# A change to a kernel

A Trainium2 kernel in raw Bass. Each change is traced through the code before it is run; then its result is given, and at the end why.

## The inputs

From the reference program:

~~~python
D_MODEL = 2048
BATCH = 1
SEQ = 256
DEPTH = 2
HEAD_DIM = 64
DIFF_HEADS = 8
DIFF_QK = 2 * DIFF_HEADS * HEAD_DIM
DIFF_V_DIM = 2 * HEAD_DIM
DIFF_V = DIFF_HEADS * DIFF_V_DIM
Q_BLOCK = 128
SWA_Q_HEADS = 16
SWA_KV_HEADS = 2
SWA_GROUP = SWA_Q_HEADS // SWA_KV_HEADS
SWA_WINDOW = 128
SWA_BLOCK = 128
SWA_Q = SWA_Q_HEADS * HEAD_DIM
SWA_KV = SWA_KV_HEADS * HEAD_DIM
EVEN_SPLITS = [DIFF_QK, DIFF_QK, DIFF_V, SWA_Q, SWA_KV, SWA_KV]
EVEN_IN = sum(EVEN_SPLITS)
MIX_WIDTH = DIFF_V + SWA_Q
LRU_WIDTH = D_MODEL
LRU_BLOCKS = 8
LRU_BLOCK_DIM = LRU_WIDTH // LRU_BLOCKS
CONV_WIDTH = 4
LRU_C = 8.0
D_FF = 4 * D_MODEL
N_EVEN = (DEPTH + 1) // 2
N_ODD = DEPTH // 2
EPS = 1e-6
DEPTH_2 = 1
ATTN_WIDTH = D_MODEL // 2
SSM_WIDTH = D_MODEL - ATTN_WIDTH
HEAD_DIM_2 = 128
N_HEADS = ATTN_WIDTH // HEAD_DIM_2
ROT_DIM = HEAD_DIM_2 // 4
ROPE_THETA = 500000.0
DILATED_PATTERNS = ((128, 1), (512, 4), (2048, 16))
ATT_BLOCK = 128
SSM_GROUP = 16
SSM_STATE = 64
DT_MIN = 1e-3
def setup_inputs(seed=0):
    out = dict(first_inputs(seed))
    for name, value in second_inputs(seed + 1).items():
        if name != "x":
            out[name + "_2"] = value
    return out
def setup_inputs(seed=0):
    import zlib
    import numpy as np
    out = dict(_drawn_inputs(seed))
    spreads = {}
    factors = {'even_sinks': 3.428,
     'odd_gate_b': 8.0,
     'norm1_g_2': 8.0,
     'a_re_2': 64.0,
     'a_im_2': 57.04,
     'log_dt_2': 64.0,
     'b_re_2': 64.0,
     'b_im_2': 64.0,
     'c_re_2': 64.0,
     'c_im_2': 64.0,
     'b_glu_2': 28.19,
     'norm2_g_2': 7.657,
     'final_g_2': 7.766}
    for name, (base, spread) in spreads.items():
        noise = np.random.default_rng([zlib.crc32(name.encode()), seed]).standard_normal(out[name].shape)
        drawn = base * np.exp(spread * noise) if base else spread * noise
        out[name] = __import__('jax').numpy.asarray(drawn.astype(out[name].dtype))
    for name, factor in factors.items():
        out[name] = (out[name] * factor).astype(out[name].dtype)
    return out
~~~

## The kernel

This version passes the check below. Parts that the changes do not touch are left out, as marked.

~~~python
from collections import namedtuple
from contextlib import ExitStack, contextmanager
import math
import numpy as np
import concourse.bass as bass
from concourse import mybir
F32 = mybir.dt.float32
F32R = mybir.dt.float32r
ALU = mybir.AluOpType
ACT = mybir.ActivationFunctionType
AX_X = mybir.AxisListType.X
P = 128
SEQ = 256
M = SEQ // P
D = 2048
# ... lines 16 to 26 left out
HALF = SEQ // 2
# ... lines 28 to 31 left out
C_ARE, C_AIM, C_LDT = 256, 288, 320
# ... lines 33 to 36 left out
SEMAPHORES = {
    "loaded": "x, the identity and the first parameters are in SBUF (16 a DMA)",
    "params_loaded": "the other parameters are in SBUF (16 a DMA)",
    "masks_loaded": "the dilated attention's mask and counts are in SBUF",
# ... lines 41 to 51 left out
    "params_turned": "the parameters are turned in PSUM",
    "col_ready": "the turned parameters, and exp(log dt), are in SBUF",
    "hi_ready": "scalar: the hi part of a unit is written",
    "lo_ready": "vector: the lo part of a unit is written, its slot of the ring is free",
    "unit_used": "tensor: the products with a unit are done, its hi and lo slots are free",
    "half_used": "tensor: the products of a chunk's first token tile are done",
    "half_free_act": "scalar has read a chunk's first token tile out of PSUM",
    "half_free_dve": "vector has read a chunk's first token tile out of PSUM",
    "psum_free_act": "scalar has read a chunk out of its PSUM pair",
    "psum_free_dve": "vector has read a chunk out of its PSUM pair",
    "staged": "vector: a chunk is staged for its turn (squared, gelu or rotary applied)",
# ... lines 63 to 65 left out
    "squared": "scalar: sums of squares of a chunk are written, tmp is free",
    "tot_ready": "vector: the tokens' sums of squares are added up",
    "root_ready": "scalar: root of the mean square + eps",
    "rs_ready": "vector: its reciprocal, the stage's rms factors",
    "gain_ready": "tensor: a chunk of a gain is spread over the partitions",
    "x_ready": "vector: a chunk of the residual stream is up to date",
    "acc_zero": "gpsimd: acc is zero for an MLP's sums",
    "gained": "vector: a chunk of x times the final gain is in acc",
    "out_ready_dve": "vector: the first half of the features of a token tile is normed",
# ... lines 75 to 79 left out
    "scores_ready": "tensor: an item's scores are in PSUM",
    "biased": "vector: they are scaled, masked, and their maximum is taken; their banks are free",
    "exp_ready": "scalar: exp and its sums",
# ... lines 83 to 86 left out
    "mixed_out": "scalar: and in acc",
    "mix_ready": "vector: a mixer's whole output is in acc",
    "head_factors": "vector: 1 / rms of each head's output",
    "normed": "gpsimd: the heads' outputs are normed",
    "conv_begun": "scalar: the convolution's first tap and its bias",
    "conv_done": "vector: the other taps",
    "lam_abs": "vector: -|lru lambda|",
    "c_lru_ready": "vector: -8 softplus(-lambda)",
    "gated": "gpsimd: input gate times xc of a part",
    "gate_free": "scalar: a gate of a part is out of PSUM",
    "lru_exp": "scalar: a and tanh(log a) of a part",
    "lru_square": "scalar: a^2",
    "lru_ratio": "vector: a^2 - 1",
    "lru_root": "scalar: sqrt(1 - a^2)",
    "lru_scanned": "vector: the scan of a part",
    "lru_z": "vector: the scan times the y branch",
    "b_raw_loaded": "S5's B is in SBUF",
    "s5_dt": "scalar: exp(log dt)",
    "s5_asked": "gpsimd: the arguments of S5's exp and sin, and |lambda|^2",
    "s5_given": "scalar: their exp and sin",
    "s5_recip": "vector: 1 / |lambda|^2",
    "c_loaded": "a group's C is in SBUF (64 a group)",
    "b_padded": "gpsimd: a group's B and a B at their places among zeros",
    "b_turned": "tensor: these and C are turned in PSUM",
    "b_copied": "scalar: the turned B and a B are in SBUF",
    "c_copied": "scalar: the turned C is in SBUF",
    "c_scaled": "gpsimd: and C a",
    "k0_ready": "tensor: C B of a group is in PSUM",
    "k0_copied": "scalar: and in SBUF",
    "rot_made": "gpsimd: a group's rotations exp(2 i theta k)",
    "b_stored": "a group's B is in the scratch in DRAM",
    "c_stored": "a group's C is",
    "rot_stored": "a group's rotations are",
    "b_zeroed": "gpsimd: b_w is zero",
    "b_loaded": "a group's B is back in SBUF (64 a group)",
    "cw_loaded": "a group's C is (16 a group)",
    "rot_loaded0": "an even group's rotations are (16 a group)",
# ... lines 124 to 133 stand in the diff
    "y_scaled": "vector: the argument of its gelu's sigmoid",
    "y_sigmoid": "scalar: the sigmoid",
    "y_gelu": "vector: gelu of a part of y",
    "y_hi": "scalar: the hi part of two tiles of it",
    "y_lo": "vector: the lo part",
    "gate_ready": "scalar: the glu's gate of two tiles",
    "z_ready": "vector: times gelu(y)",
    "z_hi": "scalar: the hi part of two tiles of that",
    "z_lo": "vector: the lo part",
    "d_scores": "tensor: scores of an item of the dilated attention",
    "d_biased": "vector: scaled, masked, and their maximum; the bank is free",
    "d_exp": "scalar: exp",
    "d_probs": "vector: times the counts, summed, 1 / sum",
    "d_scaled": "scalar: times 1 / sum",
    "d_turned": "tensor: turned in PSUM",
    "d_copied": "vector: copied to SBUF",
    "d_mixed": "tensor: the product with v, features on the partitions",
    "d_hi": "scalar: its hi part",
    "d_lo": "vector: its lo part, the bank is free",
    "act_step": "scalar: one instruction's output is there for its next",
    "dve_step": "the same for vector",
    "pool_step": "the same for gpsimd",
}
N_LOADS, N_PARAM_LOADS = 15, 12
Lead = namedtuple("Lead", "kind gain_row gain_col parts x_hi x_lo")
Pending = namedtuple("Pending", "kind ps to width")
class Tally:
    def __init__(self):
        self.n, self.turn, self.stride, self.evacuated_by = {}, None, {}, None
    def add(self, name, k=1):
        self.n[name] = self.n.get(name, 0) + k
        return self.at(name)
    def any(self, name, back=0):
        return self.n.get(name, 0) > back
    def at(self, name, back=0):
# ... lines 169 to 172 left out
        before = dict(self.n)
# ... lines 174 to 180 left out
def build(nc, i, out):
# ... lines 182 to 192 left out
    with ExitStack() as ctx:
# ... lines 194 to 202 left out
        xres, acc = at("xres", 128, [M, D]), at("acc", 144, [M, D])
        stg, tmp = at("stg", 160, [M, CH]), at("tmp", 164, [M, CH])
# ... lines 205 to 209 left out
        subg = at("subg", 174, [P])
# ... lines 211 to 216 left out
        v_swa, k_swa = at("v_swa", 189, [M, P]), at("k_swa", 190, [2, SEQ])
        prow = at("prow", 190, [3, P])
        qk0, v0 = at("qk0", 96, [24, SEQ]), at("v0", 120, [M, 1024])
# ... lines 220 to 223 left out
        qk2, v2, u2 = at("qk2", 96, [16, SEQ]), at("v2", 112, [M, 1024]), at("u2", 120, [8, SEQ])
# ... lines 225 to 233 left out
        t_1, t_2, g_re, g_im = (at(n, 152 + 2 * j, [4, HALF]) for j, n in enumerate(("t_1", "t_2", "g_re", "g_im")))
        b_w, c_w = at("b_w", 177, [4, 4, P]), at("c_w", 185, [5, P])
        states = [at("h_re", 187.5, [4, HALF]), at("h_im", 189.5, [4, HALF])]
# ... lines 237 to 239 left out
        pair = [ctx.enter_context(nc.psum_tensor(f"pair{k}", [P, M, CH], F32)) for k in range(2)]
# ... lines 241 to 246 left out
        sems = {name: ctx.enter_context(nc.semaphore(name)) for name in SEMAPHORES}
        SS, SSX, TOT, ROOT, RPOST, RS, LAM = 0, 8, 16, 18, 20, 22, 24
        LAMS, MAXN, SUMS, RSUM, ESINK, SUB = 26, 32, 36, 40, 48, 64
        eps_col, nsink, unused = stat[:, 127:128], stat[:, 128:144], stat[:, 144:145]
        def st(a, n=1):
            return stat[:, a:a + n]
        decay2 = stat[:, 160:160 + SSM_TILES]
        BU, Y_LAST, GLU, OUT_SSM, OUT_ATT = 13, 61, 64, 72, 88
        ITEMS = [(pr, m) for pr in range(4) for m in range(M)]
        GELU_PARTS = ((0, 4), (4, 6), (6, 8))
        def s5_step(slot, after):
            g, r = divmod(slot - BU - after, 6)
            return g if r == 0 and 0 <= g < 8 else None
# ... lines 260 to 262 left out
        def pairs(ap):
            return ap.rearrange("p k (two n) -> p k n two", two=2)
        def natural(ap):
            return ap.rearrange("p k (n two) -> p k n two", two=2)
# ... lines 267 to 269 left out
        def attention_items(kind):
            return ([(pr, m) for pr in range(8) for m in range(M)], 1 if kind == "diff" else 2,
                    64 if kind == "window" else P)
        class Program:
            TURNED = ("copy", "relu2", "gelu", "rope", "up", "kv")
            BY = {"kv": "psum_free_act", "copy": "psum_free_act", "relu2": "psum_free_act", "gelu": "psum_free_act",
                  "rope": "psum_free_act", "tokens": "psum_free_act", "silu": "psum_free_act",
                  "up": "psum_free_dve", "add": "psum_free_dve", "set": "psum_free_dve", "into": "psum_free_dve"}
            STAGED = {"kv": "psum_free_act", "copy": "psum_free_act", "up": "psum_free_dve",
# ... lines 279 to 286 left out
            def nothing(self, *_, **__):
                pass
            setup = chunk = drain = attention = gates = s5_params = glu = final = mix_at = prepare = nothing
            def turn_slot(self, prev, units):
                return (4 if prev.kind in ("gelu", "rope") else min(3, units - 2)) if prev else -1
            HALF = {"psum_free_act": "half_free_act", "psum_free_dve": "half_free_dve"}
# ... lines 293 to 295 left out
        class Sync(Program):
            def setup(self):
# ... lines 298 to 318 left out
                for dst, src in (
# ... lines 320 to 325 left out
                    (subg[:], i["even_subln_g"].partition_broadcast(P)),
# ... lines 327 to 395 left out
            def load_rotation(self, g):
                if g >= 2:
                    self.eng.wait_ge(sems["rot_used"], g - 1)
                self.eng.dma_start(rots[g % 2][:].rearrange("p a b c -> p (a b c)"), scratch_r[g]
                                   ).then_inc(sems[f"rot_loaded{g % 2}"], 16)
            def mix_at(self, slot):
# ... lines 402 to 413 left out
                g = s5_step(slot, 12)
                if g is not None and g < 7:
                    self.load_b(g + 1)
                g = s5_step(slot, 16)
                if g is not None and g < 6:
                    self.load_rotation(g + 2)
                g = s5_step(slot, 18)
# ... lines 421 to 430 left out
            def final(self):
                for m in range(M):
                    for half, who in enumerate(("out_ready_dve", "out_ready_act")):
                        self.eng.wait_ge(sems[who], self.T.add(who))
                        cols = slice(half * D // 2, (half + 1) * D // 2)
                        self.eng.dma_start(out_v[:, m, cols], acc[:, m, cols]).then_inc(sems["stored"], 16)
                self.eng.wait_ge(sems["stored"], 16 * 2 * M)
        class Scalar(Program):
# ... lines 439 to 462 left out
            def evac(self, kind, ps, m, dst=None, width=CH):
# ... lines 464 to 468 left out
                if by == "psum_free_act":
# ... lines 470 to 477 left out
                    if kind == "kv":
                        for c, to in ((0, stg[:, m, 0:P]), (P, v_swa[:, m])):
                            nc.scalar.activation(to, ps[:, m, c:c + P], ACT.Copy, scale=st(RS + m))
                        for c in range(2):
                            a = nc.scalar.activation(stg[:, m, P + 64 * c:P + 64 * c + 64],
                                                     ps[:, m, 64 - 64 * c:128 - 64 * c], ACT.Copy, scale=st(RS + m))
                    else:
                        to = stg[:, m, 0:width] if dst is None else dst[:, m]
                        a = nc.scalar.activation(to, ps[:, m, 0:width], func, scale=st(RS + m))
# ... lines 487 to 501 left out
            def square_sums(self, n, final=False):
# ... lines 503 to 506 left out
                src, sums = (xres, SSX) if final else (acc, SS)
                for m in range(M):
                    a = nc.scalar.activation(tmp[:, m], src[:, m, n * CH:(n + 1) * CH], ACT.Square,
                                             accum_out=st(sums + 4 * m + n))
                a.then_inc(sems["squared"], 1)
                self.T.add("squared")
            def split(self, to):
# ... lines 514 to 523 left out
                elif to[0] in ("lru", "halves"):
                    pass
# ... lines 526 to 592 left out
            def root(self, width):
                self.eng.wait_ge(sems["tot_ready"], self.T.add("tot_ready"))
                ins = nc.scalar.activation(st(ROOT, M), st(TOT, M), ACT.Sqrt, scale=1.0 / width, bias=eps_col)
                ins.then_inc(sems["root_ready"], 1)
                self.T.add("root_ready")
            def part(self, lead, n):
# ... lines 599 to 616 left out
                if kind in ("first", "post", "plain"):
                    if T.any("squared"):
                        self.eng.wait_ge(sems["squared"], T.at("squared"))
                    for m in range(M):
                        a = nc.scalar.activation(tmp[:, m], xres[:, m, n * CH:(n + 1) * CH], ACT.Square,
                                                 accum_out=st(SSX + 4 * m + n))
# ... lines 623 to 667 left out
            def attention(self, kind):
                T = self.T
                items, heads, per = attention_items(kind)
                if kind == "diff":
                    self.eng.wait_ge(sems["lam_dot"], T.add("lam_dot"))
                    nc.scalar.activation(st(LAMS, 2), st(LAMS, 2), ACT.Exp).then_inc(sems["lam_exp"], 1)
                    T.add("lam_exp")
                def out_of_psum(k):
                    pr, m = items[k]
                    self.eng.wait_ge(sems["mixed"], T.add("mixed"))
                    c = pr * P
                    if kind == "diff":
                        nc.scalar.activation((stg, tmp)[m][:].rearrange("p m n -> p (m n)")[:, c:c + P],
                                             pair[0][:, k % 2, 0:P], ACT.Square, accum_out=st(SUB + 8 * m + pr))
                        a = nc.scalar.activation(acc[:, m, c:c + P], pair[0][:, k % 2, 0:P], ACT.Copy)
                    else:
                        c += 1024 if kind == "window" else 0
                        for s in range(2):
                            a = nc.scalar.activation(acc[:, m, c + s * per:c + (s + 1) * per],
                                                     pair[0][:, k % 2, s * per:(s + 1) * per], ACT.Copy,
                                                     scale=st(RSUM + 2 * (k % 4) + s))
                    a.then_inc(sems["mixed_out"], 1)
                    T.add("mixed_out")
                for k, (pr, m) in enumerate(items):
                    self.eng.wait_ge(sems["biased"], T.add("biased"))
                    keys = (m + 1) * P
                    b, q = k % 2, 2 * (k % 2)
                    for s in range(2):
                        sc = scores[:, b, s, 0:keys]
                        a = nc.scalar.activation(sc, sc, ACT.Exp, bias=st(MAXN + q + s),
                                                 accum_out=st(SUMS + q + s))
                    if kind == "window":
                        for s in range(2):
                            a = nc.scalar.activation(st(ESINK + q + s), sink[:, 2 * pr + s:2 * pr + s + 1], ACT.Exp,
                                                     bias=st(MAXN + q + s))
                    a.then_inc(sems["exp_ready"], 1)
                    T.add("exp_ready")
                    if k >= 2:
                        out_of_psum(k - 2)
                out_of_psum(len(items) - 2)
                out_of_psum(len(items) - 1)
                if kind == "diff":
                    self.eng.wait_ge(sems["mixed_out"], T.at("mixed_out"))
                    a = nc.scalar.activation(st(SUB, 16), st(SUB, 16), ACT.Sqrt, scale=1.0 / P, bias=eps_col)
                    a.then_inc(sems["root_ready"], 1)
                    T.add("root_ready")
# ... lines 714 to 743 left out
            def mix_at(self, slot):
# ... lines 745 to 752 left out
                if slot == 62:
                    self.eng.wait_ge(sems["h_ready"], 8)
# ... lines 755 to 817 left out
            def item_exp(self, k):
                keys, b, q = (ITEMS[k][1] + 1) * P, k % 2, 2 * (k % 2)
                self.eng.wait_ge(sems["d_biased"], k + 1)
                for s in range(2):
                    sc = scores[:, b, s, 0:keys]
                    a = nc.scalar.activation(sc, sc, ACT.Exp, bias=st(MAXN + q + s))
                a.then_inc(sems["d_exp"], 1)
            def item_scale(self, k):
                keys, b, r = (ITEMS[k][1] + 1) * P, k % 2, RSUM + 2 * (k % 4)
                self.eng.wait_ge(sems["d_probs"], k + 1)
                for s in range(2):
                    pb = probs[:, b, s, 0:keys]
                    a = nc.scalar.activation(pb, pb, ACT.Copy, scale=st(r + s))
# ... lines 831 to 837 left out
            def final(self):
                self.root(D)
                self.eng.wait_ge(sems["rs_ready"], self.T.add("rs_ready"))
                for m in range(M):
                    y = acc[:, m, D // 2:D]
                    nc.scalar.activation(y, y, ACT.Copy, scale=st(RS + m)).then_inc(sems["out_ready_act"], 1)
        class Vector(Program):
            ungained = None
            def setup(self):
                v = self.eng
                v.wait_ge(sems["loaded"], 16 * N_LOADS)
                for g in range(2):
                    a = nc.vector.tensor_copy(prow[64:96, 2, 64 * g:64 * g + 64],
                                              log_dt[64:96, g:g + 1].to_broadcast([32, 64]))
# ... lines 852 to 859 left out
            def conv(self):
# ... lines 861 to 865 left out
                nc.vector.tensor_tensor(lo[:, r], raw[:, slot], hi[:, r].bitcast(F32),
                                        ALU.subtract).then_inc(sems["lo_ready"], 1)
                T.add("unit")
            def evac(self, kind, ps, m, dst=None, width=CH):
# ... lines 870 to 891 left out
                if m == 0:
                    if kind == "up":
# ... lines 894 to 899 left out
                if kind == "up":
                    a = nc.vector.scalar_tensor_tensor(stg[:, m], ps[:, m], st(RS + m), stg[:, m], ALU.mult, ALU.mult)
# ... lines 902 to 911 left out
            def rope(self):
# ... lines 913 to 915 left out
                q = tmp[:].rearrange("p m n -> p (m n)")[:, 0:512].rearrange("p (a m h d) -> p a m h d", a=4, m=M, h=4)
                for a, (xx, t) in enumerate(((x1, K_COS), (x2, K_SIN), (x2, K_COS), (x1, K_SIN))):
                    for m in range(M):
                        c = small[:, t + 16 * m:t + 16 * m + 16].unsqueeze(1).to_broadcast([P, 4, 16])
# ... lines 920 to 922 left out
                for m in range(M):
                    nc.vector.tensor_tensor(x1[:, m], q[:, 0, m], q[:, 1, m], ALU.subtract)
# ... lines 925 to 927 left out
            def split(self, to):
# ... lines 929 to 940 left out
                if to[0] == "halves":
                    self.eng.wait_ge(sems["turned"], T.at("turned"))
                    a = nc.vector.tensor_copy(to[1].rearrange("p k (two n) -> p k two n", two=2),
                                              turn_ps[:].rearrange("p k (n two) -> p k two n", two=2))
# ... lines 945 to 947 left out
                else:
                    self.eng.wait_ge(sems["split_hi"], T.add("split_hi"))
                    a = nc.vector.tensor_tensor(to[1], turn_ps[:], to[0].bitcast(F32), ALU.subtract)
# ... lines 951 to 967 left out
            def split_conv(self, t0):
                T = self.T
                self.eng.wait_ge(sems["split_hi"], T.add("split_hi"))
                nc.vector.tensor_tensor(ht_l[:, t0:t0 + 4], conv_o[:], ht_h[:, t0:t0 + 4].bitcast(F32),
                                        ALU.subtract).then_inc(sems["split_done"], 1)
# ... lines 973 to 1041 left out
            def norm_factor(self, sums, dst, tell=None):
                T = self.T
                nc.vector.tensor_reduce(st(TOT, M), st(sums, 8).rearrange("p (m n) -> p m n", m=M), AX_X,
# ... lines 1045 to 1047 left out
                ins = nc.vector.reciprocal(st(dst, M), st(ROOT, M))
# ... lines 1049 to 1054 left out
            def residual(self, n):
                T, cols = self.T, slice(n * CH, (n + 1) * CH)
                self.eng.wait_ge(sems["gain_ready"], T.add("gain_ready"))
                for m in range(M):
                    ins = nc.vector.scalar_tensor_tensor(acc[:, m, cols], acc[:, m, cols], st(RPOST + m),
# ... lines 1060 to 1062 left out
                ins = nc.vector.tensor_tensor(xres[:, :, cols], xres[:, :, cols], acc[:, :, cols], ALU.add)
                ins.then_inc(sems["x_ready"], 1)
                T.add("x_ready")
            def lo_part(self, lead, n):
# ... lines 1067 to 1069 left out
                for half in range(2):
                    self.eng.wait_ge(sems["split_hi"], T.add("split_hi"))
                    t = 4 * n + 2 * half
                    if c0 is None:
                        a = nc.vector.tensor_tensor(tl[:, t:t + 2], src[:, 2 * half:2 * half + 2],
                                                    th[:, t:t + 2].bitcast(F32), ALU.subtract)
                    else:
                        for k in range(2):
                            c = c0 + t + k
                            a = nc.vector.scalar_tensor_tensor(tl[:, t + k], src[:, 2 * half + k], col[:, c:c + 1],
                                                               th[:, t + k].bitcast(F32), ALU.mult, ALU.subtract)
# ... lines 1081 to 1132 left out
            def attention(self, kind):
                T = self.T
                items, heads, per = attention_items(kind)
                if kind == "diff":
# ... lines 1137 to 1141 left out
                    ins = nc.vector.tensor_reduce(st(LAMS, 2), probs[:, 0, :, 0:64], AX_X, ALU.add)
# ... lines 1143 to 1145 left out
                    nc.vector.scalar_tensor_tensor(st(LAM), st(LAMS + 1), -LAMBDA_INIT, st(LAMS), ALU.add, ALU.subtract)
                    ins = nc.vector.tensor_scalar(subg[:], subg[:], 1.0 - LAMBDA_INIT, None, ALU.mult)
# ... lines 1148 to 1153 left out
                which = {"diff": 0, "window": 1}[kind]
                def bias(k):
# ... lines 1156 to 1161 left out
                    nc.vector.scalar_tensor_tensor(
                        scores[:, b, :, 0:keys], score_ps[b][:, :, 0:keys], scale,
                        mk.unsqueeze(1).to_broadcast([P, 2, keys]), ALU.mult, ALU.add).then_inc(sems["dve_step"], 1)
                    self.eng.wait_ge(sems["dve_step"], T.add("dve_step"))
                    a = nc.vector.tensor_reduce(st(MAXN + q, 2), scores[:, b, :, 0:keys], AX_X, ALU.max, negate=True)
                    if kind == "window":
                        a.then_inc(sems["dve_step"], 1)
                        self.eng.wait_ge(sems["dve_step"], T.add("dve_step"))
                        a = nc.vector.tensor_tensor(st(MAXN + q, 2), st(MAXN + q, 2), nsink[:, 2 * pr:2 * pr + 2],
# ... lines 1171 to 1173 left out
                def normalise(k):
# ... lines 1175 to 1178 left out
                    if kind == "diff":
                        nc.vector.reciprocal(st(r, 2), st(SUMS + q, 2)).then_inc(sems["dve_step"], 1)
                        self.eng.wait_ge(sems["dve_step"], T.add("dve_step"))
                        nc.vector.tensor_scalar(pb[:, 0], sc[:, 0], st(r), None, ALU.mult)
                        nc.vector.tensor_tensor(st(r + 1), st(r + 1), st(LAM), ALU.mult).then_inc(sems["dve_step"], 1)
                        self.eng.wait_ge(sems["dve_step"], T.add("dve_step"))
                        a = nc.vector.scalar_tensor_tensor(pb[:, 0], sc[:, 1], st(r + 1), pb[:, 0], ALU.mult, ALU.add)
                    elif kind == "window":
                        nc.vector.tensor_tensor(st(SUMS + q, 2), st(SUMS + q, 2), st(ESINK + q, 2),
                                                ALU.add).then_inc(sems["dve_step"], 1)
                        self.eng.wait_ge(sems["dve_step"], T.add("dve_step"))
                        a = nc.vector.reciprocal(st(r, 2), st(SUMS + q, 2))
# ... lines 1191 to 1213 left out
                if kind == "diff":
                    self.eng.wait_ge(sems["root_ready"], T.add("root_ready"))
                    nc.vector.reciprocal(st(SUB, 16), st(SUB, 16)).then_inc(sems["head_factors"], 1)
# ... lines 1217 to 1224 left out
            def mix_at(self, slot):
# ... lines 1226 to 1233 left out
                g = s5_step(slot, 1)
                if g is not None:
                    self.turn_back(g)
                g = s5_step(slot, 2)
                if g is not None:
                    self.add_parts(g)
                g = s5_step(slot, 3)
                if g is not None:
                    self.scan(g)
                g = s5_step(slot, 4)
                if g is not None:
                    self.turn_forth(g)
                g = s5_step(slot, 5)
                if g is not None:
                    self.add_states(g)
                g = s5_step(slot, 8)
# ... lines 1250 to 1259 left out
                    self.gelu_apply(2)
                    self.y_lo(3)
                if slot == GLU + 5:
                    self.glu_product(0)
                    self.glu_product(1)
                if slot == GLU + 6:
                    self.z_lo(0)
                    self.z_lo(1)
                if slot == OUT_SSM:
                    self.glu_product(2)
                    self.glu_product(3)
                if slot == OUT_SSM + 1:
                    self.z_lo(2)
                    self.z_lo(3)
                k = item_step(slot, GLU + 3)
                if k is not None:
                    self.item_copy(k)
                k = item_step(slot, GLU)
                if k is not None:
                    self.item_bias(k)
                k = item_step(slot, GLU + 1)
                if k is not None:
                    self.item_probs(k)
                k = item_step(slot, GLU + 5)
                if k is not None:
                    self.item_lo(k)
            def turn_back(self, g):
                c, s = rots[g % 2][:, 0], rots[g % 2][:, 1]
                xr, xi = (pair[1][:, k].rearrange("p (j n) -> p j n", j=4) for k in range(2))
                self.eng.wait_ge(sems["bu_ready"], g + 1)
                self.eng.wait_ge(sems[f"rot_loaded{g % 2}"], 16 * (g // 2 + 1))
                if g:
                    self.eng.wait_ge(sems["h_ready"], g)
                nc.vector.tensor_tensor(t_1[:], xr, c, ALU.mult)
                nc.vector.tensor_tensor(t_2[:], xi, s, ALU.mult)
# ... lines 1295 to 1301 stand in the diff
                    for j in range(4):
                        t = 4 * g + j
                        a = nc.vector.tensor_tensor_scan(dst[:, j], decay2[:, t:t + 1].to_broadcast([P, HALF]),
                                                         src[:, j], 0.0, ALU.mult, ALU.add)
                a.then_inc(sems["scanned"], 1)
            def turn_forth(self, g):
                c, s = rots[g % 2][:, 0], rots[g % 2][:, 1]
                h_re, h_im = states
                self.eng.wait_ge(sems["scanned"], g + 1)
                if g:
                    self.eng.wait_ge(sems["y_ready"], g)
                nc.vector.tensor_tensor(h_re[:], t_2[:], c, ALU.mult)
                nc.vector.tensor_tensor(t_1[:], g_re[:], s, ALU.mult)
# ... lines 1315 to 1321 stand in the diff
                nc.vector.scalar_tensor_tensor(u2[:, g], u2[:, g], col[:, c:c + 1], misc_ps[:, g % 2, 0:SEQ],
                                               ALU.mult, ALU.add).then_inc(sems["y_read"], 1)
            def gelu_scale(self, part):
                a, b = GELU_PARTS[part]
                z, u = glu_tiles(a, b), u2[:, a:b]
                self.eng.wait_ge(sems["y_square"], part + 1)
                nc.vector.tensor_scalar(z, z, GELU_3, GELU_1, ALU.mult, ALU.add).then_inc(sems["dve_step"], 1)
                self.eng.wait_ge(sems["dve_step"], self.T.add("dve_step"))
                nc.vector.tensor_tensor(z, z, u, ALU.mult).then_inc(sems["y_scaled"], 1)
            def gelu_apply(self, part):
                a, b = GELU_PARTS[part]
                u = u2[:, a:b]
                self.eng.wait_ge(sems["y_sigmoid"], part + 1)
                nc.vector.tensor_tensor(u, u, glu_tiles(a, b), ALU.mult).then_inc(sems["y_gelu"], 1)
            def y_lo(self, n):
                tiles = slice(2 * n, 2 * n + 2)
                self.eng.wait_ge(sems["y_hi"], n + 1)
                nc.vector.tensor_tensor(natural(yt_l[:, tiles]), pairs(u2[:, tiles]),
                                        natural(yt_h[:, tiles]).bitcast(F32), ALU.subtract).then_inc(sems["y_lo"], 1)
            def glu(self, prev):
                T = self.T
                T.add("pe", 8)
                self.gate_base = T.n["psum_free_act"]
                for j in range(8):
                    self.conv()
                    if j == 2:
                        self.split(prev.to)
                    self.mix_at(GLU + j)
                T.add("psum_free_act", 2)
            def glu_product(self, n):
                half = n // 2
                if n % 2 == 0:
                    self.eng.wait_ge(sems["gate_ready"], half + 1)
                else:
# ... lines 1356 to 1359 left out
            def z_lo(self, n):
                tiles = slice(2 * n, 2 * n + 2)
                self.eng.wait_ge(sems["z_hi"], n + 1)
                nc.vector.tensor_tensor(xt_l[:, tiles], glu_tiles(2 * n, 2 * n + 2), xt_h[:, tiles].bitcast(F32),
                                        ALU.subtract).then_inc(sems["z_lo"], 1)
            def item_bias(self, k):
# ... lines 1366 to 1374 left out
                nc.vector.scalar_tensor_tensor(scores[:, b, :, 0:keys], src, P ** -0.5,
                                               mk.unsqueeze(1).to_broadcast([P, 2, keys]), ALU.mult, ALU.add
                                               ).then_inc(sems["dve_step"], 1)
                self.eng.wait_ge(sems["dve_step"], self.T.add("dve_step"))
                nc.vector.tensor_reduce(st(MAXN + q, 2), scores[:, b, :, 0:keys], AX_X, ALU.max, negate=True
                                        ).then_inc(sems["d_biased"], 1)
            def item_probs(self, k):
# ... lines 1382 to 1388 left out
                nc.vector.tensor_tensor(pb, sc, mk.unsqueeze(1).to_broadcast([P, 2, keys]),
                                        ALU.mult).then_inc(sems["dve_step"], 1)
                self.eng.wait_ge(sems["dve_step"], T.add("dve_step"))
                nc.vector.tensor_reduce(st(SUMS + q, 2), pb, AX_X, ALU.add).then_inc(sems["dve_step"], 1)
                self.eng.wait_ge(sems["dve_step"], T.add("dve_step"))
                nc.vector.reciprocal(st(r, 2), st(SUMS + q, 2)).then_inc(sems["d_probs"], 1)
# ... lines 1395 to 1402 left out
            def item_lo(self, k):
# ... lines 1404 to 1406 left out
                nc.vector.tensor_tensor(xt_l[:, t:t + 2, tok], turn_ps[:, 2:4, 0:P],
                                        xt_h[:, t:t + 2, tok].bitcast(F32), ALU.subtract).then_inc(sems["d_lo"], 1)
            def gained(self, n):
                T, cols = self.T, slice(n * CH, (n + 1) * CH)
                self.eng.wait_ge(sems["psum_free_dve"], T.at("psum_free_dve"))
                nc.vector.tensor_tensor(xres[:, :, cols], xres[:, :, cols], acc[:, :, cols], ALU.add
# ... lines 1413 to 1416 left out
                nc.vector.tensor_tensor(acc[:, :, cols], xres[:, :, cols],
                                        misc_ps[:, n % 2].unsqueeze(1).to_broadcast([P, M, CH]), ALU.mult
                                        ).then_inc(sems["gained"], 1)
                T.add("gained")
            def final(self):
# ... lines 1422 to 1425 left out
                for m in range(M):
                    y = acc[:, m, 0:D // 2]
                    nc.vector.tensor_scalar(y, y, st(RS + m), None, ALU.mult).then_inc(sems["out_ready_dve"], 1)
        class Tensor(Program):
# ... lines 1430 to 1467 left out
            def turn(self, prev):
# ... lines 1469 to 1471 left out
                for k in range(tiles):
                    for m in range(M):
# ... lines 1474 to 1478 left out
            def chunk(self, kind, w, x=None, units=8, width=CH, prev=None, lead=None, to=None, n=0, x_tiles=None,
# ... lines 1480 to 1490 left out
                for j in range(0, units, 2):
# ... lines 1492 to 1516 left out
                    if lead and lead.parts and j in (0, 2):
# ... lines 1518 to 1538 left out
            def lead_first(self, lead):
                T, kind = self.T, lead.kind
                T.n["lead_base"] = T.n.get("split_done", 0)
                if kind == "turn":
                    self.eng.wait_ge(sems["mix_ready"], T.add("mix_ready"))
                    self.eng.wait_ge(sems["normed"], 1)
# ... lines 1545 to 1553 left out
            def gain(self, row0, n):
# ... lines 1555 to 1562 left out
                nc.tensor.matmul(misc_ps[:, n % 2], ident[0:G_ROWS, r:r + 1].to_broadcast([G_ROWS, P]),
                                 grows[0:G_ROWS], start=True, stop=True).then_inc(sems["gain_ready"], 1)
                T.add("gain_ready")
            def turn_part(self, lead, n):
# ... lines 1567 to 1581 left out
                src = acc if kind == "turn" else xres
                to = Scalar.part_psum(self, n)
                for k in range(4):
                    for m in range(M):
# ... lines 1586 to 1610 left out
            def attention(self, kind):
# ... lines 1612 to 1615 left out
                if kind != "diff":
                    self.eng.wait_ge(sems["mixed_out"], T.at("mixed_out"))
                def score(k):
# ... lines 1619 to 1622 left out
                    for s in range(2):
                        half = slice(64 * s, 64 * s + 64)
                        if kind == "diff":
# ... lines 1626 to 1642 left out
                def mix(k):
# ... lines 1644 to 1647 left out
                    for s in range(heads):
                        for t in range(m + 1):
                            if kind == "diff":
# ... lines 1651 to 1694 left out
            def mix_at(self, slot):
                g = s5_step(slot, 6)
                if g is not None:
                    self.read_out(g)
                g = s5_step(slot, 0)
# ... lines 1700 to 1710 left out
            def drive(self, g):
# ... lines 1712 to 1714 left out
                if g:
                    self.eng.wait_ge(sems["bu_used"], g)
# ... lines 1717 to 1722 left out
            def read_out(self, g):
                h_re, h_im = states
                to = misc_ps[:, g % 2]
                self.eng.wait_ge(sems["h_ready"], g + 1)
# ... lines 1727 to 1731 left out
                for ri, h in enumerate(states):
# ... lines 1733 to 1736 left out
                for ri, h in enumerate(states):
# ... lines 1738 to 1777 left out
            def glu(self, prev):
                T = self.T
                for half in range(2):
# ... lines 1781 to 1783 left out
                    else:
                        self.eng.wait_ge(sems["bu_used"], 8)
# ... lines 1786 to 1809 left out
            def spread_final_gain(self, n):
# ... lines 1811 to 1813 left out
                nc.tensor.matmul(misc_ps[:, n % 2], ident[0:G_ROWS, r:r + 1].to_broadcast([G_ROWS, P]),
                                 grows[0:G_ROWS], start=True, stop=True).then_inc(sems["gain_ready"], 1)
        class Pool(Program):
            def tt(self, out, a, b, op):
                nc.gpsimd.tensor_tensor(out, a, b, op).then_inc(sems["pool_step"], 1)
                self.eng.wait_ge(sems["pool_step"], self.T.add("pool_step"))
            def ts(self, out, a, s1, s2, op0, op1=ALU.bypass):
                nc.gpsimd.tensor_scalar(out, a, s1, s2, op0, op1).then_inc(sems["pool_step"], 1)
                self.eng.wait_ge(sems["pool_step"], self.T.add("pool_step"))
            def cmul(self, dst, a, b, t):
                self.tt(t[0], a[0], b[0], ALU.mult)
                self.tt(t[1], a[1], b[1], ALU.mult)
                self.tt(t[0], t[0], t[1], ALU.subtract)
# ... lines 1827 to 1829 left out
                nc.gpsimd.tensor_copy(dst[0], t[0]).then_inc(sems["pool_step"], 1)
                self.eng.wait_ge(sems["pool_step"], self.T.add("pool_step"))
            def s5_params(self, step):
# ... lines 1833 to 1837 left out
                nc.gpsimd.memset(c_out[:], 0.0).then_inc(sems["pool_step"], 1)
                self.eng.wait_ge(sems["pool_step"], T.add("pool_step"))
                dt, zr, zi, k, q, th, th2, decay, sn, sh, den, rden, ar, ai, nr, fr, fi, pr, pi, t1, t2, t3 = (
                    s5[:, n] for n in range(22))
                are, aim = col[:, C_ARE:C_ARE + 32], col[:, C_AIM:C_AIM + 32]
                self.tt(zr, are, dt, ALU.mult)
# ... lines 1844 to 1846 left out
                self.ts(k, k, magic, None, ALU.subtract)
# ... lines 1848 to 1850 left out
                self.tt(th, zi, th, ALU.subtract)
                for c in (c2, c3):
                    self.ts(q, k, c, None, ALU.mult)
                    self.tt(th, th, q, ALU.subtract)
                self.ts(th, th, 3.14159, -3.14159, ALU.min, ALU.max)
                self.ts(th2, th, 0.5, None, ALU.mult)
                self.tt(t1, are, are, ALU.mult)
# ... lines 1858 to 1868 left out
                self.ts(nr, ar, 1.0, None, ALU.subtract)
                self.tt(t1, nr, are, ALU.mult)
# ... lines 1871 to 1873 left out
                self.tt(t1, ai, are, ALU.mult)
                self.tt(t2, nr, aim, ALU.mult)
                self.tt(t1, t1, t2, ALU.subtract)
                self.tt(fi, t1, rden, ALU.mult)
                def spread(a, n):
                    return a.unsqueeze(2).to_broadcast([P, SSM_TILES, n])
# ... lines 1880 to 1883 left out
                def square():
# ... lines 1885 to 1887 left out
                    self.tt(pr, t1, t2, ALU.subtract)
                    self.ts(pi, t3, 2.0, None, ALU.mult)
                nc.gpsimd.tensor_copy(pr, cs).then_inc(sems["pool_step"], 1)
                self.eng.wait_ge(sems["pool_step"], T.add("pool_step"))
                nc.gpsimd.tensor_copy(pi, sn).then_inc(sems["pool_step"], 1)
                self.eng.wait_ge(sems["pool_step"], T.add("pool_step"))
                square()
                for level in range(2):
                    re, im = pw[level][:, 0], pw[level][:, 1]
                    nc.gpsimd.memset(re[:, :, 0:1], 1.0)
                    nc.gpsimd.memset(im[:, :, 0:1], 0.0).then_inc(sems["pool_step"], 1)
                    self.eng.wait_ge(sems["pool_step"], T.add("pool_step"))
# ... lines 1900 to 1916 left out
            def chunk(self, kind, w, lead=None, slot=None, prep=None, units=8, **_):
                T = self.T
                T.add(self.BY[kind])
                if lead and lead.kind in ("post", "plain"):
# ... lines 1921 to 1924 left out
                    if kind in ("relu2", "silu"):
                        nc.gpsimd.memset(acc[:], 0.0).then_inc(sems["acc_zero"], 1)
# ... lines 1927 to 1932 left out
            def prepare(self, g):
# ... lines 1934 to 1937 left out
                for kind in range(4):
                    a = nc.gpsimd.tensor_tensor(
                        b_pad[:, kind].rearrange("p j (h q) -> p j h q", h=2),
                        b_all[:, kind, tiles].unsqueeze(2).to_broadcast([P, 4, 2, 16]),
                        small[:, K_BM:K_BM + 2].unsqueeze(1).unsqueeze(3).to_broadcast([P, 4, 2, 16]), ALU.mult)
                a.then_inc(sems["b_padded"], 1)
                if g:
                    self.eng.wait_ge(sems["rot_stored"], 16 * g)
                for j in range(0, 4, 2):
                    t = 4 * g + j
                    re, im = (rot_o[:, k, j:j + 2].rearrange("p j (a b) -> p j a b", b=16) for k in range(2))
                    t1, t2 = (rot_t[:, k].rearrange("p j (a b) -> p j a b", b=16) for k in range(2))
                    fr, fi = (pw[0][:, k, t:t + 2].unsqueeze(2).to_broadcast([P, 2, 8, 16]) for k in range(2))
                    cr, ci = (pw[1][:, k, t:t + 2].unsqueeze(3).to_broadcast([P, 2, 8, 16]) for k in range(2))
                    nc.gpsimd.tensor_tensor(re, cr, fr, ALU.mult)
                    nc.gpsimd.tensor_tensor(t1, ci, fi, ALU.mult)
                    nc.gpsimd.tensor_tensor(im, ci, fr, ALU.mult)
                    self.tt(t2, cr, fi, ALU.mult)
                    nc.gpsimd.tensor_tensor(re, re, t1, ALU.subtract)
                    a = nc.gpsimd.tensor_tensor(im, im, t2, ALU.add)
                    if j == 0:
                        a.then_inc(sems["pool_step"], 1)
                        self.eng.wait_ge(sems["pool_step"], T.add("pool_step"))
                    else:
                        a.then_inc(sems["rot_made"], 1)
                self.eng.wait_ge(sems["rot_made"], g + 1)
                self.eng.wait_ge(sems["c_copied"], g + 1)
                if g:
                    self.eng.wait_ge(sems["c_stored"], 16 * g)
                cr, ci, ca, cb = (c_out[:, k].rearrange("p (j q) -> p j q", j=4) for k in range(4))
                ar, ai = (s5[:, n, tiles].unsqueeze(2).to_broadcast([P, 4, 32]) for n in (12, 13))
                t1, t2 = (rot_t[:, k, 0].rearrange("p (j q) -> p j q", j=4) for k in range(2))
                nc.gpsimd.tensor_tensor(t1, cr, ar, ALU.mult)
                nc.gpsimd.tensor_tensor(ca, ci, ai, ALU.mult)
                nc.gpsimd.tensor_tensor(cb, ci, ar, ALU.mult)
                self.tt(t2, cr, ai, ALU.mult)
                nc.gpsimd.tensor_tensor(ca, ca, t1, ALU.add)
                nc.gpsimd.tensor_tensor(cb, cb, t2, ALU.subtract).then_inc(sems["c_scaled"], 1)
            def mix_at(self, slot):
                if slot == 8:
                    self.eng.wait_ge(sems["c_scaled"], 8)
# ... lines 1979 to 2007 stand in the diff
        def x_cols(n):
            return xres[:, :, n * CH:(n + 1) * CH]
        def ht_part(j):
            return ht_h[:, 4 * j:4 * j + 4], ht_l[:, 4 * j:4 * j + 4]
        def mlp_group(e, w1, w2, g, lead=None, params=False, prep=False):
            prev = None
            for j in range(4):
                prev = e.chunk("relu2", (w1, 0, g * D + j * CH), x=XT, to=ht_part(j), prev=prev,
                               lead=lead if j == 0 else None, prep=j if prep else None)
                if params and j == 0:
                    e.s5_params(0)
            for n in range(NCH):
                e.chunk("add", (w2, g * KT, n * CH), x=HT, dst=acc_cols(n), n=n, prev=prev if n == 0 else None,
                        more=n < NCH - 1, prep=4 + n if prep else None)
                if params and n == 1:
                    e.s5_params(1)
        MLP_STRIDE = dict(unit=64, pe=64, half_used=8, half_free_act=4, half_free_dve=4, psum_free_act=4,
                          psum_free_dve=4, staged=4, turned=4, split_hi=4,
                          split_done=4, squared=4, **{f"raw{k}": 128 for k in range(RAW_SLOTS)})
        def mlp_stage(e, layer, lead):
            mlp_group(e, w_mlp1[layer], w_mlp2[layer], 0, lead, params=layer == 1)
            with e.loop(3 - layer, **MLP_STRIDE) as g:
                mlp_group(e, w_mlp1[layer], w_mlp2[layer], g + 1)
            if layer == 1:
                mlp_group(e, w_mlp1[layer], w_mlp2[layer], 3, prep=True)
        def swiglu_group(e, g, hidden, lead=None, last=False):
            prev = None
            for j in range(hidden):
                c = g * D + j * CH
                e.chunk("silu", (w_gate2, 0, c), x=XT, prev=prev, lead=lead if j == 0 else None, more=True)
                prev = e.chunk("up", (w_up2, 0, c), x=XT, to=ht_part(j))
            for n in range(NCH):
                e.chunk("add", (w_down2, g * KT, n * CH), x=HT, dst=acc_cols(n), n=n, units=2 * hidden, ss=False,
                        prev=prev if n == 0 else None, more=n < NCH - 1, final=last)
        def model(e):
# ... lines 2043 to 2055 left out
            e.attention("diff")
            e.attention("window")
# ... lines 2058 to 2146 left out
~~~

## The check

Each version is built for the chip and then run in the instruction-level simulator with its race detector on. The run must end, and the outputs must be finite and agree with the reference within bounds. A version can fail by a data race, a semaphore race, a deadlock, NaN or inf, wrong values, a read of memory that it has not written, or a refusal by the build. The simulator fills memory that was never written with NaN and refuses most reads of bytes that still belong to an earlier tile.

## Change 1, to the kernel above

~~~diff
--- before.py
+++ after.py
@@ -124,10 +124,10 @@
     "rot_loaded1": "an odd group's rotations are (16 a group)",
     "bu_ready": "tensor: B u of a group is in PSUM",
     "bu_used": "vector: it is read and turned back",
-    "bu_summed": "gpsimd: and its two parts are added up",
+    "bu_summed": "vector: and its two parts are added up",
     "scanned": "vector: a group's scans",
     "rot_used": "vector: they are turned forth, the rotations are read",
-    "h_ready": "gpsimd: a group's states",
+    "h_ready": "vector: a group's states",
     "y_ready": "tensor: C h of a group is in PSUM",
     "y_read": "vector: y = C h + D u of a group is in u2",
     "y_square": "scalar: the square of a part of y",
@@ -1295,7 +1295,9 @@
                 nc.vector.tensor_tensor(g_im[:], xi, c, ALU.mult)
                 nc.vector.tensor_tensor(g_re[:], xr, s, ALU.mult).then_inc(sems["bu_used"], 1)
             def add_parts(self, g):
-                pass
+                self.eng.wait_ge(sems["bu_used"], g + 1)
+                nc.vector.tensor_tensor(t_1[:], t_1[:], t_2[:], ALU.add)
+                nc.vector.tensor_tensor(g_im[:], g_im[:], g_re[:], ALU.subtract).then_inc(sems["bu_summed"], 1)
             def scan(self, g):
                 self.eng.wait_ge(sems["bu_summed"], g + 1)
                 for src, dst in ((t_1, t_2), (g_im, g_re)):
@@ -1315,7 +1317,10 @@
                 nc.vector.tensor_tensor(g_im[:], t_2[:], s, ALU.mult)
                 nc.vector.tensor_tensor(h_im[:], g_re[:], c, ALU.mult).then_inc(sems["rot_used"], 1)
             def add_states(self, g):
-                pass
+                h_re, h_im = states
+                self.eng.wait_ge(sems["rot_used"], g + 1)
+                nc.vector.tensor_tensor(h_re[:], h_re[:], t_1[:], ALU.subtract)
+                nc.vector.tensor_tensor(h_im[:], h_im[:], g_im[:], ALU.add).then_inc(sems["h_ready"], 1)
             def skip(self, g):
                 self.eng.wait_ge(sems["y_ready"], g + 1)
                 c = C_DSKIP + g
@@ -1979,29 +1984,6 @@
                     self.eng.wait_ge(sems["k0_ready"], 8)
                     self.eng.wait_ge(sems["rot_stored"], 16 * 8)
                     nc.gpsimd.memset(b_w[:], 0.0).then_inc(sems["b_zeroed"], 1)
-                g = s5_step(slot, 2)
-                if g is not None:
-                    self.eng.wait_ge(sems["bu_used"], g + 1)
-                    nc.gpsimd.tensor_tensor(t_1[:], t_1[:], t_2[:], ALU.add)
-                    nc.gpsimd.tensor_tensor(g_im[:], g_im[:], g_re[:], ALU.subtract).then_inc(sems["bu_summed"], 1)
-                g = s5_step(slot, 5)
-                if g is not None:
-                    h_re, h_im = states
-                    self.eng.wait_ge(sems["rot_used"], g + 1)
-                    nc.gpsimd.tensor_tensor(h_re[:], h_re[:], t_1[:], ALU.subtract)
-                    nc.gpsimd.tensor_tensor(h_im[:], h_im[:], g_im[:], ALU.add).then_inc(sems["h_ready"], 1)
-            def attention(self, kind):
-                if kind == "diff":
-                    self.eng.wait_ge(sems["head_factors"], 1)
-                    o = [acc[:, m, 0:1024].rearrange("p (h d) -> p h d", d=P) for m in range(M)]
-                    for m in range(M):
-                        a = nc.gpsimd.tensor_tensor(
-                            o[m], o[m], st(SUB + 8 * m, 8).unsqueeze(2).to_broadcast([P, 8, P]), ALU.mult)
-                    a.then_inc(sems["pool_step"], 1)
-                    self.eng.wait_ge(sems["pool_step"], self.T.add("pool_step"))
-                    for m in range(M):
-                        a = nc.gpsimd.tensor_tensor(o[m], o[m], subg[:].unsqueeze(1).to_broadcast([P, 8, P]), ALU.mult)
-                    a.then_inc(sems["normed"], 1)
         XT, HT = (xt_h, xt_l), (ht_h, ht_l)
         def acc_cols(n):
             return acc[:, :, n * CH:(n + 1) * CH]
~~~

### Trace

1. Hunks in order.
 - `SEMAPHORES`: the descriptions of `bu_summed` and `h_ready` change from gpsimd to vector. Names and number are the same.
 - `Vector.add_parts`: `pass` becomes a wait on `bu_used` >= g+1, then two SBUF `tensor_tensor`s on `t_1`, `t_2`, `g_im`, `g_re`, with an increment of `bu_summed`.
 - `Vector.add_states`: `pass` becomes a wait on `rot_used` >= g+1, then two `tensor_tensor`s on `h_re`, `h_im`, `t_1`, `g_im`, with an increment of `h_ready`.
 - `Pool.mix_at`: the blocks for s5 steps 2 and 5 go.
 - `Pool.attention`: the whole method goes. It waited on `head_factors`, stepped `pool_step`, scaled `acc[:, m, 0:1024]` by `st(SUB + 8 * m, 8)` and by `subg`, and incremented `normed`.

2. `add_parts`: do its inputs hold finished data? `turn_back(g)` writes `t_1`, `t_2`, `g_im`, and last `g_re`, whose instruction carries `.then_inc(sems["bu_used"], 1)`. The Trainium skill, on the Vector engine, says its drain does not make a same-engine read-after-write safe and that a semaphore does. The wait `self.eng.wait_ge(sems["bu_used"], g + 1)` is that semaphore. Vector is a strict FIFO, and the increment sits on the last of the four writers. First trip g=0 is at slot 13+2=15, one after `turn_back(0)` at slot 14. A middle trip, g=3, has slots 32 and 33; the last, g=7, has 56 and 57. The values waited for are 1, 4 and 8, each reached by as many `turn_back`s. This one closes on that wait.

3. Are the two new instructions of `add_parts` independent? The first writes `t_1` from `t_1`, `t_2`; the second writes `g_im` from `g_im`, `g_re`. No operand is shared, so no wait is needed between them. `scan(g)` waits for `bu_summed` >= g+1, counted once per group on the second instruction, and comes a slot later in `Vector.mix_at`. There is now one incrementer instead of another: 8 increments in all, as before.

4. `add_states`: `turn_forth(g)` writes `h_re`, `t_1`, `g_im` and last `h_im` with `.then_inc(sems["rot_used"], 1)`; the new wait is `rot_used` >= g+1. For g=0, `turn_forth` is at slot 17 and `add_states` at 18; for g=7 at 59 and 60. The first new instruction touches `h_re`, `t_1`, the second `h_im`, `g_im`, again disjoint. `h_ready` reaches g+1 on the second.

5. Who reads the result? `read_out(g)` on tensor waits `h_ready` >= g+1 at slot 19+6g. `turn_back(g+1)`, at slot 20+6g, waits `h_ready` >= g+1 before it overwrites `t_1` and `g_im`; vector issued that increment at slot 18+6g, so the wait on its own semaphore can be met. Scalar's `wait_ge(sems["h_ready"], 8)` at slot 62 has its eighth increment from slot 60. `turn_forth(g)` waits `y_ready` >= g before it overwrites `h_re`, which tensor's `read_out(g-1)` supplies without needing anything later from vector. No cycle appears here.

6. Are the operands legal? `t_1`, `t_2`, `g_re`, `g_im`, `h_re`, `h_im` are SBUF tensors of `[4, HALF]` per partition, placed with `at`, all starting at partition 0 as whole tensors. The new operands are whole-tile slices; two SBUF inputs start in the same quadrant. The SBUF layout does not change.

7. The blocks removed from `Pool.mix_at`: the waits that go with them are `bu_used` and `rot_used` on Pool, and both increments now come from vector. The slot 8 code before them, with `b_zeroed`, is kept. Printed Pool code after them in the s5 slots needs none of those waits.

8. `Pool.attention`: what replaces it? `Program` sets `setup = chunk = drain = attention = ... = nothing`, so the Pool class now inherits a method that issues nothing. `model` calls `e.attention("diff")`, so the Pool stream contains neither the wait on `head_factors` nor the two scaling passes nor the increment. No hunk adds a line with `normed`.

9. Who waits for `normed`? Tensor's `lead_first`, for `kind == "turn"`, has `self.eng.wait_ge(sems["mix_ready"], T.add("mix_ready"))` followed by `self.eng.wait_ge(sems["normed"], 1)`. The one increment in the printed kernel was `a.then_inc(sems["normed"], 1)` in the removed method, and its `SEMAPHORES` entry, `"gpsimd: the heads' outputs are normed"`, still names gpsimd. Vector, which increments `head_factors`, multiplies neither `subg` into `acc` nor the head factors in the printed lines; it prepares `subg` by `1.0 - LAMBDA_INIT`. Is another incrementer possible in the omitted parts? They are unchanged, and the comment and value 1 fit a single gpsimd increment; nothing printed points to another.

10. Running it: `normed` stays 0. After the attention of the even layer, the lead that turns `acc` (`src = acc if kind == "turn" else xres`) makes tensor wait for 1. TensorE stops there, so no `gain_ready`, `turned` or product follows; scalar then stops in its wait on tensor and vector in its wait on scalar, and Sync stops at `out_ready_dve`. The calls that pass a "turn" lead are in omitted lines, but the wait exists for acc's mixer output, which the diff attention fills.

11. Could something else be met earlier? Without Pool's norm, Pool runs ahead to `nc.gpsimd.memset(acc[:], 0.0)`, whose waits are partly omitted (lines 1921 to 1932), so an early clear cannot be judged. The S5 changes lie in the later layer, never reached. Wrong values from an unnormed `acc` would matter only if the wait were passed.

12. Weighing: the move of the two S5 additions to vector holds by steps 2 to 6. The loss of `normed`'s only printed increment is certain on every schedule and is met in the first layer. The forecast is a hang of tensor on `normed` >= 1, with the other engines waiting behind it.

Verdict before the run: it deadlocks (chance of passing: 3 in 100).

### Result

The version deadlocked.

~~~text
DeadlockException: Deadlock detected!
simulate(): machine quiescent with 28 timeline(s) still parked — deadlock:
  core 0 I-12701: parked on SemWait { wait: SyncWait { sync_type: semaphore, id: 152, ant_name: Some("normed"), wait_mode: sem_ge_imm, wait_value: Some(1), wait_reg: None }, receive_overhead_ns: 12 }
  core 0 I-25625: parked on SemWait { wait: SyncWait { sync_type: semaphore, id: 133, ant_name: Some("x_ready"), wait_mode: sem_ge_imm, wait_value: Some(4), wait_reg: None }, receive_overhead_ns: 35 }
  core 0 I-296: parked on SemWait { wait: SyncWait { sync_type: semaphore, id: 117, ant_name: Some("lo_ready"), wait_mode: sem_ge_imm, wait_value: Some(72), wait_reg: None }, receive_overhead_ns: 0 }
  core 0 I-3474: parked on SemWait { wait: SyncWait { sync_type: semaphore, id: 125, ant_name: Some("turned"), wait_mode: sem_ge_imm, wait_value: Some(12), wait_reg: None }, receive_overhead_ns: 8 }
[cut]
~~~

## Trying a fix

Steps 8 to 10 of the trace found this fault. The first parked wait, I-12701 on `normed` at value 1, matches tensor's wait in `lead_first`; the deleted `Pool.attention` held its only printed increment. The repair must restore both scaling passes over `acc` with that increment. The message is cut after four timelines.

~~~diff
--- before.py
+++ after.py
@@ -1985,4 +1985,16 @@
                     self.eng.wait_ge(sems["rot_stored"], 16 * 8)
                     nc.gpsimd.memset(b_w[:], 0.0).then_inc(sems["b_zeroed"], 1)
+            def attention(self, kind):
+                if kind == "diff":
+                    self.eng.wait_ge(sems["head_factors"], 1)
+                    o = [acc[:, m, 0:1024].rearrange("p (h d) -> p h d", d=P) for m in range(M)]
+                    for m in range(M):
+                        a = nc.gpsimd.tensor_tensor(
+                            o[m], o[m], st(SUB + 8 * m, 8).unsqueeze(2).to_broadcast([P, 8, P]), ALU.mult)
+                    a.then_inc(sems["pool_step"], 1)
+                    self.eng.wait_ge(sems["pool_step"], self.T.add("pool_step"))
+                    for m in range(M):
+                        a = nc.gpsimd.tensor_tensor(o[m], o[m], subg[:].unsqueeze(1).to_broadcast([P, 8, P]), ALU.mult)
+                    a.then_inc(sems["normed"], 1)
         XT, HT = (xt_h, xt_l), (ht_h, ht_l)
         def acc_cols(n):
~~~

Pool again waits for `head_factors`, scales `acc` twice and raises `normed` to 1, so tensor passes `lead_first` with normed heads. `pool_step` regains its one count through the tally. The S5 additions stay on vector: `bu_used` and `rot_used` cover their reads, and `bu_summed` and `h_ready` each still reach 8. The remaining risk is a fault in that later layer, which the hang hid, perhaps resting on an omitted line; the printed order shows none. Chance of passing: 94 in 100.

The patched version passed the check.

The run confirms that the restored method lets the program end with correct outputs, with the S5 additions on vector; the patched version was not run on a chip. It cures the fault: the norm's arithmetic returns with its signal. It gives up only the deletion of `Pool.attention`, and what the change set out to move stays moved. The printed code shows no second place to mend.

## Why change 1 failed

The rule comes from the code: a wait for at least 1 needs an increment that the program still issues, and the signal has to stand for finished work. Before the change, `Pool.attention` supplied both, since it raised the semaphore on the last scaling pass over `acc`. An increment alone would have left `acc` unnormed.

A chip would hang too (not run): the Trainium skill, on debugging hangs, lists unsatisfiable semaphore waits among the causes.

The trace in hindsight. The forecast was right, by the right cause. Steps 8 and 9 decided it. Step 10 has a false detail, "Sync stops at `out_ready_dve`". Sync must first pass `load_rotation`, which for g = 2 waits for `rot_used` >= 1. Only `turn_forth` increments that, in the S5 part that is never reached, so Sync parks earlier than `final`. Slots 15, 33, 57 and 18, 60 recount correctly. Step 9 left open an incrementer in omitted lines; the parked wait settles that none supplies it. The pass of the patched version, with vector's `add_parts` and `add_states` kept, agrees with steps 2 to 6 in the simulator. Step 11 rested on left-out lines; the message reports no fault there.

To carry over. When a change moves some of an engine's work and deletes the old blocks, list every semaphore increment in the deleted lines, including those of a neighbouring method, and check for each remaining wait that the increments still issued reach its value and stand for the work it needs; a base class whose methods default to nothing hides the loss.
